# A change to a kernel

A Trainium2 kernel in raw Bass. Each change is traced through the code before it is run; then its result is given, and at the end why.

## The inputs

From the reference program:

~~~python
D_MODEL = 1024
BATCH = 1
SEQ = 256
DEPTH = 1
ATTN_HEADS = 8
ATTN_HEAD_DIM = 64
ATTN_WIDTH = ATTN_HEADS * ATTN_HEAD_DIM
MOBA_BLOCK = 256
MOBA_TOP_K = 3
Q_BLOCK = 128
MLSTM_HEADS = 4
MLSTM_HEAD_DIM = 128
MLSTM_WIDTH = MLSTM_HEADS * MLSTM_HEAD_DIM
MLSTM_CHUNK = 128
CONV_WIDTH = 4
FFN_HIDDEN = -(-8 * D_MODEL // (3 * 256)) * 256
NORM_EPS = 1e-6
IN_SPLITS = (ATTN_WIDTH, ATTN_WIDTH, ATTN_WIDTH,
             MLSTM_WIDTH, MLSTM_WIDTH, MLSTM_WIDTH, MLSTM_WIDTH,
             MLSTM_HEADS, MLSTM_HEADS, D_MODEL, D_MODEL)
IN_WIDTH = sum(IN_SPLITS)
kernel_name = 'hybrid_moba_mlstm_swiglu'
_drawn_inputs = setup_inputs
def setup_inputs(seed: int = 0) -> dict:
    key = jax.random.key(seed)
    ks = jax.random.split(key, 16)
    f32 = jnp.float32
    nrm = lambda k, shp: jax.random.normal(k, shp, f32)
    return {
        'x': nrm(ks[0], (BATCH, SEQ, D_MODEL)),
        'mix_norm_g': 1.0 + 0.02 * nrm(ks[1], (DEPTH, D_MODEL)),
        'w_in': nrm(ks[2], (DEPTH, D_MODEL, IN_WIDTH)) * D_MODEL ** -0.5,
        'conv_qk': nrm(ks[3], (DEPTH, CONV_WIDTH, 2 * MLSTM_WIDTH)) * CONV_WIDTH ** -0.5,
        'b_igate': 0.1 * nrm(ks[4], (DEPTH, MLSTM_HEADS)),
        'b_fgate': jnp.linspace(3.0, 6.0, MLSTM_HEADS, dtype=f32)[None, :] + 0.1 * nrm(ks[5], (DEPTH, MLSTM_HEADS)),
        'mlstm_norm_g': 1.0 + 0.02 * nrm(ks[6], (DEPTH, MLSTM_WIDTH)),
        'w_out_attn': nrm(ks[7], (DEPTH, ATTN_WIDTH, D_MODEL)) * ATTN_WIDTH ** -0.5,
        'w_out_mlstm': nrm(ks[8], (DEPTH, MLSTM_WIDTH, D_MODEL)) * MLSTM_WIDTH ** -0.5,
        'w_o': nrm(ks[9], (DEPTH, D_MODEL, D_MODEL)) * D_MODEL ** -0.5,
        'ffn_norm_g': 1.0 + 0.02 * nrm(ks[10], (DEPTH, D_MODEL)),
        'w_ffn_gate': nrm(ks[11], (DEPTH, D_MODEL, FFN_HIDDEN)) * D_MODEL ** -0.5,
        'w_ffn_up': nrm(ks[12], (DEPTH, D_MODEL, FFN_HIDDEN)) * D_MODEL ** -0.5,
        'w_ffn_down': nrm(ks[13], (DEPTH, FFN_HIDDEN, D_MODEL)) * FFN_HIDDEN ** -0.5,
        'final_norm_g': 1.0 + 0.02 * nrm(ks[14], (D_MODEL,)),
    }
def setup_inputs(seed=0):
    import zlib
    import numpy as np
    out = dict(_drawn_inputs(seed))
    spreads = {}
    factors = {'mix_norm_g': 2.738,
     'b_igate': 64.0,
     'mlstm_norm_g': 5.43,
     'ffn_norm_g': 4.402,
     'final_norm_g': 8.265}
    for name, (base, spread) in spreads.items():
        noise = np.random.default_rng([zlib.crc32(name.encode()), seed]).standard_normal(out[name].shape)
        drawn = base * np.exp(spread * noise) if base else spread * noise
        out[name] = jnp.asarray(drawn.astype(out[name].dtype))
    for name, factor in factors.items():
        out[name] = (out[name] * factor).astype(out[name].dtype)
    return out
~~~

## The kernel

This version passes the check below. Parts that the changes do not touch are left out, as marked.

~~~python
from contextlib import ExitStack
import concourse.bass as bass
from concourse import mybir
ALU = mybir.AluOpType
ACT = mybir.ActivationFunctionType
F32 = mybir.dt.float32
F32R = mybir.dt.float32r
BF16 = mybir.dt.bfloat16
P = 128
S = 256
T = S // P
D = 1024
KT = D // P
H_A, D_A = 8, 64
H_M, D_M = 4, 128
W_A, W_M = H_A * D_A, H_M * D_M
CONV = 4
F = 2816
EPS = 1e-6
MASKED = -1e30
LOWEST = -3.0e38
Q_A, K_A, V_A = 0, W_A, 2 * W_A
Q_M = 3 * W_A
K_M, V_M, O_M = Q_M + W_M, Q_M + 2 * W_M, Q_M + 3 * W_M
I_M = Q_M + 4 * W_M
G_A = I_M + 2 * H_M
G_M = G_A + D
CH = 2048
RAW = 3
RING = 6
BLOCKS = [Q_M, K_M, Q_A, K_A, V_A, V_M, O_M, G_A, G_A + 512, G_M, G_M + 512]
FEATURE_MAJOR = 4
GATES = 7
NB = len(BLOCKS)
C_OUT = 2 * NB
C_WO = C_OUT + 4
C_FFN = C_WO + 4
FG = F // 256
FIRST = 0
QUARTERS = tuple(slice(D // 4 * n, D // 4 * (n + 1)) for n in range(4))
HALVES = (slice(0, D // 2), slice(D // 2, D))
WARM = 23
AHEAD = 4
def slot_of(c):
    return c % RING
def build(nc, x, mix_norm_g, w_in, conv_qk, b_igate, b_fgate, mlstm_norm_g, w_out_attn,
# ... lines 47 to 56 left out
    with ExitStack() as ctx:
        def sb(name, shape, dt=F32):
            return ctx.enter_context(nc.sbuf_tensor(name, shape, dt))
        def sem(name):
            return ctx.enter_context(nc.semaphore(name))
# ... lines 62 to 67 left out
        yT_lo = sb("yT_lo", [P, 8, S], F32R)
# ... lines 69 to 77 left out
        ident = sb("ident", [P, P])
# ... lines 79 to 85 left out
        rcol = sb("rcol", [P, 16])
# ... lines 87 to 113 left out
        wif = yT_hi[:, :, :].rearrange("p f n -> p (f n)")[:, 0:KT * 100].rearrange("p (k n) -> p k n", k=KT)
        row_i, row_f, row_l, row_b = (o_sb[0:H_M, n * S:(n + 1) * S] for n in range(4))
        row_m, row_e = (v_ml[0:H_M, n * S:(n + 1) * S] for n in range(2))
        row_one = w_ml[0:H_M, 0:S]
        wif_pad = w_ml[:, 512:512 + KT * 36].rearrange("p (k n) -> p k n", k=KT)
        wif_raw = w_ml[:, 1024:1024 + KT * 8].rearrange("p (k n) -> p k n", k=KT)
        dist = w_ml[:, 1100:1100 + 384]
        sel = pT[0:36, :, :].rearrange("p e n -> p (e n)")[:, 0:512]
        sel_r = yT_lo[0:36, 0:2, :].rearrange("p f n -> p (f n)")
        m_rows = yT_lo[0:36, 2, :]
        pp = ctx.enter_context(nc.psum_tensor("pp", [P, 4, 512], F32))
        pa = ctx.enter_context(nc.psum_tensor("pa", [P, 4, 512], F32))
        xT = [pa[:, k % 4, k // 4 * S:(k // 4 + 1) * S] for k in range(KT)]
        def score_bank(p, e):
            return pa[:, 2 * (1 - p % 2) + e, :]
        def pT_of(p):
            return (region_a[:, 0:768].rearrange("p (e n) -> p e n", e=2) if p == 1 else pT)
        NUM_BANK = (3, 0, 1, 3)
        def conv_in(ft):
            return pp[:, ft, 0:S] if ft < 4 else k_in[:, ft - 4, :]
# ... lines 134 to 150 left out
        chunk_used = sem("chunk_used")
        ones_set = sem("ones_set")
        pool_step = sem("pool_step")
        ident_set = sem("ident_set")
        wif_zeroed = sem("wif_zeroed")
        sel_set = sem("sel_set")
        sel_r_set = sem("sel_r_set")
        mrow_hi_set = sem("mrow_hi_set")
        mrow_lo_set = sem("mrow_lo_set")
        alibi_set = sem("alibi_set")
        sumsq_done = sem("sumsq_done")
        rstd_done = sem("rstd_done")
        normed = sem("normed")
        squares_warm = sem("squares_warm")
        first_half_loaded = sem("first_half_loaded")
        row_hi = [sem(f"row_hi{k}") for k in range(3)]
        meansq_set = sem("meansq_set")
        quarter_normed = sem("quarter_normed")
        first_half_lo = sem("first_half_lo")
# ... lines 170 to 178 left out
        proj_free = [sem(f"proj_free{s}") for s in range(2)]
# ... lines 180 to 190 left out
        exp_m_done = sem("exp_m_done")
        cols_turned = sem("cols_turned")
        m_spread = sem("m_spread")
        rcol_set = sem("rcol_set")
# ... lines 195 to 197 left out
        w_ready = sem("w_ready")
# ... lines 199 to 254 left out
        def as_source(ap, src):
            return ap.rearrange("p (k n) -> p k n", n=src.shape[-1])
        @block.sync
        def _(sp):
            def load(c, src):
                if c >= RAW:
                    sp.wait_ge(lo_ready, c - RAW + 1)
                if c == RAW:
                    sp.wait_ge(first_half_lo, 1)
                if c == 0:
                    sp.dma_start(as_source(w_raw[:, 0, 0:CH // 2], src), src[:, 0:2]).then_inc(first_half_loaded, 16)
                    sp.dma_start(as_source(w_raw[:, 0, CH // 2:CH], src), src[:, 2:4]).then_inc(chunk_loaded[0], 16)
                else:
                    sp.dma_start(as_source(w_raw[:, c % RAW, :], src), src).then_inc(chunk_loaded[c % RAW], 16)
# ... lines 269 to 307 left out
            def link(ins):
                steps[0] += 1
                ins.then_inc(pool_step, 1)
                pool.wait_ge(pool_step, steps[0])
            def rsqrt(n):
                pool.wait_ge(sumsq_done, 2 * n - 3)
                link(nc.gpsimd.tensor_scalar(meansq[:, n:n + 1], sumsq[:, 2 * n:2 * n + 1], EPS, None, ALU.add))
                pool.wait_ge(sumsq_done, 2 * n - 2)
                link(nc.gpsimd.tensor_tensor(meansq[:, n:n + 1], meansq[:, n:n + 1],
                                             sumsq[:, 2 * n + 1:2 * n + 2], ALU.add))
                nc.gpsimd.tensor_tensor(rstd[:, n:n + 1], meansq[:, n:n + 1], minus_half[:, 0:1],
                                        ALU.pow).then_inc(rstd_done, 1)
# ... lines 320 to 363 left out
            def out_gain(t, h):
                pool.wait_ge(x3_done[2 * t + h], 1)
                nc.gpsimd.tensor_tensor(rb_t[:, t, HALVES[h]], x_t[:, t, HALVES[h]], gain_fin[:, HALVES[h]], ALU.mult
                                        ).then_inc(gained[2 * t + h], 1)
            def out_rsqrt(t):
                pool.wait_ge(x3_meansq_set[t], 1)
                nc.gpsimd.tensor_tensor(rstd[:, 4 + t:5 + t], meansq[:, 4 + t:5 + t], minus_half[:, 0:1],
                                        ALU.pow).then_inc(rstd_done, 1)
# ... lines 372 to 376 left out
        def _(act):
            def split_hi(c):
                act.wait_ge(chunk_loaded[c % RAW], 16 * (c // RAW + 1))
                if c >= RING:
                    act.wait_ge(chunk_used, c - RING + 1)
                nc.scalar.activation(w_hi[:, slot_of(c), :], w_raw[:, c % RAW, :], ACT.Copy).then_inc(hi_ready, 1)
            def square(n, h, wait, value):
                act.wait_ge(wait, value)
                if n > 2 or h:
                    act.wait_ge(sumsq_done, 2 * n + h - 4)
                half = slice(512 * h, 512 * (h + 1))
                nc.scalar.activation(o_sb[:, half], x_t[:, n % 2, half], ACT.Square, scale=D ** -0.5,
                                     accum_out=sumsq[:, 2 * n + h:2 * n + h + 1]).then_inc(sumsq_done, 1)
            def turn_hi(e, t, banks):
                for b in range(2):
                    act.wait_ge(turned, 2 * e + b + 1)
                    nc.scalar.activation(hT_hi[:, 4 * b:4 * b + 4, t * P:(t + 1) * P],
                                         banks[b].rearrange("p (k n) -> p k n", k=4), ACT.Copy).then_inc(hT_hi_set, 1)
            def tap3(n):
                if n < 2:
                    act.wait_ge(chunk_used, 2)
                else:
                    act.wait_ge(k_in_set, n - 1)
                if n == 0:
                    act.wait_ge(vcol_set, 1)
                for ft in (2 * n, 2 * n + 1):
                    col = 4 + 3 * 8 + ft
                    ins = nc.scalar.activation(qk_m[:, ft, :], conv_in(ft), ACT.Copy, scale=vcol[:, col:col + 1])
                ins.then_inc(tap3_done, 1)
            def copy_k_in(h):
                act.wait_ge(chunk_used, 3 + h)
                nc.scalar.activation(k_in[:, 2 * h:2 * h + 2, :], pa[:, 2 * h:2 * h + 2, S:2 * S], ACT.Copy
                                     ).then_inc(k_in_rest, 1)
            def copy_rest(c):
                b, h = divmod(c, 2)
                act.wait_ge(chunk_used, c + 1)
                ft = 4 * (b - 2) + 2 * h
                nc.scalar.activation(qk_a[:, ft:ft + 2, :], pp[:, 2 * h:2 * h + 2, S:2 * S], ACT.Copy
                                     ).then_inc(qk_rest, 1)
            def read_block(b, dst, func):
                for t in range(T):
                    if t == 0:
                        act.wait_ge(tile0_done, b - FEATURE_MAJOR + 1)
                    else:
                        act.wait_ge(chunk_used, 2 * b + 2)
                    nc.scalar.activation(dst(t), pp[:, 2 * (b % 2) + t, :], func).then_inc(proj_free[b % 2], 1)
            def read_gate(b):
                n = b - GATES
                read_block(b, lambda t: (ra_t, rb_t)[n // 2][:, t, 512 * (n % 2):512 * (n % 2 + 1)], ACT.Sigmoid)
            def softmax_exp(p):
                act.wait_ge(nsmax_set, p + 1)
                for e in range(2):
                    for lo, hi, q in ((0, 128, 0), (128, 384, 1)):
                        n = 4 * p + 2 * e + q
                        part = prob[:, p % 2, e, lo:hi]
                        ins = nc.scalar.activation(part, part, ACT.Exp, bias=nsmax[:, n:n + 1],
                                                   scale=D_A ** -0.5, accum_out=ssum[:, n:n + 1])
                ins.then_inc(exp_done, 1)
            def copy_pT(p):
                act.wait_ge(prob_turned, p + 1)
                if p == 0:
                    act.wait_ge(m_spread, 1)
                elif p == 1:
                    act.wait_ge(qk_m_done, H_M)
                else:
                    act.wait_ge(pv_done, (1, 3)[p - 2])
                for e in range(2):
                    ins = nc.scalar.activation(pT_of(p)[:, e, :], score_bank(p, e)[:, 0:384], ACT.Copy)
                ins.then_inc(pT_set, 1)
            def ya_hi(p):
                act.wait_ge(pv_done, p + 1)
                nc.scalar.activation(yT_hi[:, p, :], pa[:, 2, p % 2 * S:(p % 2 + 1) * S], ACT.Copy).then_inc(ya_hi_set, 1)
            def ya_hi_first():
                act.wait_ge(pv_done, 2)
                nc.scalar.activation(yT_hi[:, 0:2, :], pa[:, 0, :].rearrange("p (f n) -> p f n", f=2), ACT.Copy
                                     ).then_inc(ya_hi_set, 2)
            def norm_half1(t):
                act.wait_ge(rstd_done, t + 1)
                nc.scalar.activation(rb_t[:, t, HALVES[1]], x_t[:, t, HALVES[1]], ACT.Copy, scale=rstd[:, t:t + 1]
                                     ).then_inc(half1_normed, 1)
            def xT_hi(k):
                act.wait_ge(turned, k + 1)
                nc.scalar.activation(hT_hi[:, k, :], xT[k], ACT.Copy, scale=gcol[:, k:k + 1]).then_inc(hT_hi_set, 1)
            act.dma_start(gain_rows, mix_norm_g.rearrange("a (k p) -> (a k) p", p=P)).then_inc(gain_loaded, 16)
            act.wait_ge(squares_warm, 1)
# ... lines 462 to 473 left out
            act.wait_ge(first_half_loaded, 16)
            nc.scalar.activation(w_hi[:, 0, 512:1024], w_raw[:, 0, 512:1024], ACT.Copy).then_inc(row_hi[1], 1)
            for k in range(1, 4):
                xT_hi(k)
# ... lines 478 to 482 left out
            for c in range(2, AHEAD):
                split_hi(c)
                if c == 2:
                    act.wait_ge(wif_padded, 2)
                    nc.scalar.activation(wif[:, :, 0:36], wif_pad, ACT.Copy).then_inc(wif_hi_set, 1)
                    nc.scalar.activation(wif[:, :, 36:64], wif_pad[:, :, 4:32], ACT.Copy).then_inc(wif_hi_set, 1)
            for c in range(C_OUT):
                if c == 1:
                    act.wait_ge(sel_set, 1)
                    nc.scalar.activation(sel_r, sel, ACT.Copy).then_inc(sel_r_set, 1)
                    nc.scalar.activation(m_rows, sel[:, 0:S], ACT.Copy, scale=0.0).then_inc(sel_r_set, 1)
                if c == 3:
                    act.wait_ge(scans_done, 1)
                    nc.scalar.activation(m_rows[0:H_M, :], row_m, ACT.Copy).then_inc(mrow_hi_set, 1)
                    nc.scalar.activation(row_e, row_e, ACT.Exp, scale=-1.0).then_inc(exp_m_done, 1)
                    tap3(2)
                if c in (4, 5):
                    for n in ((0, 1, 2), (3,))[c - 4]:
                        act.wait_ge(conv_step, 6 * (n + 1))
                        nc.scalar.activation(qk_m[:, 2 * n:2 * n + 2, :], qk_m[:, 2 * n:2 * n + 2, :],
                                             ACT.Silu).then_inc(silu_done, 1)
                if c == 5:
                    act.wait_ge(m_spread, 1)
                    act.wait_ge(rcol_set, 1)
                    act.wait_ge(alibi_set, 2)
                    for h in range(H_M):
                        neg_m = pa[:, 2 + h // 2, (h % 2) * S:(h % 2 + 1) * S]
                        nc.scalar.activation(wm[:, h, 0:S], neg_m, ACT.Exp, bias=rcol[:, h:h + 1]
                                             ).then_inc(w_exp_done, 1)
                        nc.scalar.activation(wm[:, h, S:384], neg_m[:, 128:256], ACT.Exp,
                                             bias=rcol[:, 4 + h:5 + h]).then_inc(w_exp_done, 1)
                if c == 10:
                    softmax_exp(0)
                    softmax_exp(1)
                if c == 12:
                    copy_pT(0)
                    copy_pT(1)
                if c == 14:
                    ya_hi_first()
                    softmax_exp(2)
                if c == 15:
# ... lines 524 to 539 left out
                if c == 1:
                    tap3(0)
                    tap3(1)
                    act.wait_ge(gate_rows_set, 1)
                    nc.scalar.activation(row_l, row_l, ACT.Exp).then_inc(exp1_done, 1)
                    act.wait_ge(exp1_done, 1)
                    nc.scalar.activation(row_l, row_l, ACT.Ln, bias=1.0).then_inc(log_done, 1)
                elif c == 2:
                    copy_k_in(0)
                    copy_k_in(1)
                elif c == 4:
                    copy_rest(5)
                elif c == 7:
                    copy_rest(7)
                elif c == 9:
                    read_block(4, lambda t: va[:, t], ACT.Copy)
                elif c in (16, 18, 20):
                    read_gate(c // 2 - 1)
                if c == 21:
                    read_gate(NB - 1)
                    for b in range(2):
                        act.wait_ge(ym_turned, b + 1)
                        for f in range(2):
                            h = 2 * b + f
# ... lines 564 to 592 left out
            def hidden(i, g):
                def two(ap):
                    return ap[:, g % 2, :].rearrange("p (f n) -> p f n", f=2)
                act.wait_ge(chunk_used, i * 6 + (C_FFN + 3 * g))
                if i is not FIRST:
                    act.wait_ge(a_lo_set, i * 2 + (g - 1))
                nc.scalar.activation(two(hid), pa[:, 0:2, S:2 * S], ACT.Copy).then_inc(gate_rest, 1)
                act.wait_ge(chunk_used, i * 6 + (C_FFN + 3 * g + 1))
                nc.scalar.activation(two(up_sum), pa[:, 2:4, S:2 * S], ACT.Copy).then_inc(up_rest, 1)
                act.wait_ge(gate_summed, i * 2 + g)
                nc.scalar.activation(hid[:, g % 2, :], hid[:, g % 2, :], ACT.Silu).then_inc(silu_f_done, 1)
# ... lines 604 to 621 left out
            def out_square(n, ready, cols):
                act.wait_ge(ready, 1)
                if n:
                    act.wait_ge(x3_squares, n)
                nc.scalar.activation(o_sb[:, 0:cols.stop - cols.start], x_t[:, n // 2, cols], ACT.Square, scale=D ** -0.5,
                                     accum_out=sumsq[:, 8 + n:9 + n]).then_inc(x3_squares, 1)
            def out_scale(t, h, ready):
                act.wait_ge(gained[2 * t + h], 1)
                act.wait_ge(rstd_done, 5 + t)
                nc.scalar.activation(rb_t[:, t, HALVES[h]], rb_t[:, t, HALVES[h]], ACT.Copy, scale=rstd[:, 4 + t:5 + t]
                                     ).then_inc(ready, 1)
# ... lines 633 to 642 left out
        def _(dve):
            steps = [0]
            def link(ins):
                steps[0] += 1
                ins.then_inc(dve_step, 1)
                dve.wait_ge(dve_step, steps[0])
            def split_lo(c):
                dve.wait_ge(hi_ready, c + 1)
                nc.vector.tensor_tensor(w_lo[:, slot_of(c), :], w_raw[:, c % RAW, :],
                                        w_hi[:, slot_of(c), :].bitcast(F32), ALU.subtract).then_inc(lo_ready, 1)
            def turn_lo(e, t, banks):
                for b, bank in enumerate(banks):
                    dve.wait_ge(hT_hi_set, 2 * e + b + 1)
                    part = (slice(None), slice(4 * b, 4 * b + 4), slice(t * P, (t + 1) * P))
                    nc.vector.tensor_tensor(hT_lo[part], bank.rearrange("p (k n) -> p k n", k=4),
                                            hT_hi[part].bitcast(F32), ALU.subtract).then_inc(hT_lo_set, 1)
            def conv(n):
                dve.wait_ge(tap3_done, n + 1)
                for s in range(1, CONV):
                    for f in range(2):
                        ft = 2 * n + f
                        col = 4 + (CONV - 1 - s) * 8 + ft
                        step = 6 * n + 2 * (s - 1) + f
                        if s > 1:
                            dve.wait_ge(conv_step, step - 1)
                        ins = nc.vector.scalar_tensor_tensor(
                            out=qk_m[:, ft, s:S], in0=conv_in(ft)[:, 0:S - s],
                            scalar=vcol[:, col:col + 1], in1=qk_m[:, ft, s:S], op0=ALU.mult, op1=ALU.add)
                        ins.then_inc(conv_step, 1)
            def k_in_sum(h):
                dve.wait_ge(k_in_rest, h + 1)
                nc.vector.tensor_tensor(k_in[:, 2 * h:2 * h + 2, :], pa[:, 2 * h:2 * h + 2, 0:S],
                                        k_in[:, 2 * h:2 * h + 2, :], ALU.add).then_inc(k_in_set, 1)
            def qk_sum(c):
                b, h = divmod(c, 2)
                dve.wait_ge(qk_rest, c - 3)
                ft = 4 * (b - 2) + 2 * h
                nc.vector.tensor_tensor(qk_a[:, ft:ft + 2, :], pp[:, 2 * h:2 * h + 2, 0:S], qk_a[:, ft:ft + 2, :],
                                        ALU.add).then_inc(proj_free[h], 1)
            def score_w(h):
                dve.wait_ge(qk_m_done, h + 1)
                if h == 0:
                    dve.wait_ge(w_masked, 2)
                nc.vector.scalar_tensor_tensor(out=wm[:, h, :], in0=pa[:, h, 0:384], scalar=D_M ** -0.5,
                                               in1=wm[:, h, :], op0=ALU.mult, op1=ALU.mult).then_inc(w_ready, 1)
            def score_max(p):
                dve.wait_ge(alibi_set, 2)
                if p >= 2:
                    dve.wait_ge(prob_turned, p - 1)
                for e in range(2):
                    dve.wait_ge(scores_done, 2 * p + e + 1)
                    for lo, hi, q in ((0, 128, 0), (128, 384, 1)):
                        n = 4 * p + 2 * e + q
                        ins = nc.vector.tensor_tensor_reduce(
                            out=prob[:, p % 2, e, lo:hi], in0=score_bank(p, e)[:, lo:hi],
                            in1=alibi[:, 2 * p + e, lo:hi], scale=1.0, scalar=LOWEST, op0=ALU.add,
                            op1=ALU.max, accum_out=smax[:, n:n + 1])
                    ins.then_inc(scores_read, 1)
                dve.wait_ge(scores_read, 2 * p + 2)
                nc.vector.tensor_scalar(nsmax[:, 4 * p:4 * p + 4], smax[:, 4 * p:4 * p + 4], -D_A ** -0.5, None,
                                        ALU.mult).then_inc(nsmax_set, 1)
            def prob_scale(p):
                dve.wait_ge(exp_done, p + 1)
                link(nc.vector.reciprocal(sinv[:, 4 * p:4 * p + 4], ssum[:, 4 * p:4 * p + 4]))
                for e in range(2):
                    for lo, hi, q in ((0, 128, 0), (128, 384, 1)):
                        n = 4 * p + 2 * e + q
                        part = prob[:, p % 2, e, lo:hi]
                        ins = nc.vector.tensor_scalar(part, part, sinv[:, n:n + 1], None, ALU.mult)
                ins.then_inc(prob_ready, 1)
            def ya_lo(p):
                dve.wait_ge(ya_hi_set, p + 1)
                nc.vector.tensor_tensor(yT_lo[:, p, :], pa[:, 2, p % 2 * S:(p % 2 + 1) * S], yT_hi[:, p, :].bitcast(F32),
                                        ALU.subtract).then_inc(ya_lo_set, 1)
            def ya_lo_first():
                dve.wait_ge(ya_hi_set, 2)
                nc.vector.tensor_tensor(yT_lo[:, 0:2, :], pa[:, 0, :].rearrange("p (f n) -> p f n", f=2),
                                        yT_hi[:, 0:2, :].bitcast(F32), ALU.subtract).then_inc(ya_lo_set, 2)
            def head_out(h):
                dve.wait_ge(num_done, h + 1)
                if h == 0:
                    dve.wait_ge(proj_free[0], 6)
                both = pa[:, NUM_BANK[h], 0:2 * (D_M + 1)].rearrange("p (t n) -> p t n", t=T)
                link(nc.vector.scalar_tensor_tensor(
                    out=den[:, 2 * h:2 * h + 2], in0=both[:, :, D_M], scalar=-1.0,
                    in1=rcol[:, 8:16].rearrange("p (t h) -> p t h", t=T)[:, :, h], op0=ALU.mult, op1=ALU.max))
                link(nc.vector.tensor_tensor(den[:, 2 * h:2 * h + 2], both[:, :, D_M], den[:, 2 * h:2 * h + 2],
                                             ALU.max))
                link(nc.vector.reciprocal(dinv[:, 2 * h:2 * h + 2], den[:, 2 * h:2 * h + 2]))
                for t in range(T):
                    part = o_t[:, t, h * D_M:(h + 1) * D_M]
                    ins = nc.vector.scalar_tensor_tensor(
# ... lines 735 to 744 left out
            def merge(t, n):
                if t == 0 and n == 0:
                    dve.wait_ge(proj_free[0], 10)
                    dve.wait_ge(proj_free[1], 8)
                if t == 0:
                    dve.wait_ge(mixed, n + 3)
                else:
                    dve.wait_ge(chunk_used, C_OUT + n + 3)
                part = (slice(None), t, slice(512 * n, 512 * (n + 1)))
                link(nc.vector.tensor_tensor(ra_t[part], (pa, pp)[t][:, 2 * n, :], ra_t[part], ALU.mult))
                link(nc.vector.tensor_tensor(rb_t[part], (pa, pp)[t][:, 2 * n + 1, :], rb_t[part], ALU.mult))
                nc.vector.tensor_tensor(ra_t[part], ra_t[part], rb_t[part], ALU.add).then_inc(merged, 1)
            def residual(t, n, bank, done, value, ready):
                half = slice(512 * n, 512 * (n + 1))
                dve.wait_ge(done, value)
                nc.vector.tensor_tensor(x_t[:, t, half], bank, x_t[:, t, half], ALU.add).then_inc(ready, 1)
            def norm(n, gain):
                t = n % 2
                dve.wait_ge(rstd_done, n + 1)
                for h in range(2):
                    half = slice(512 * h, 512 * (h + 1))
                    nc.vector.scalar_tensor_tensor(out=rb_t[:, t, half], in0=x_t[:, t, half],
                                                   scalar=rstd[:, n:n + 1], in1=gain[:, half],
                                                   op0=ALU.mult, op1=ALU.mult).then_inc(normed, 1)
            def xT_lo(k):
                dve.wait_ge(hT_hi_set, k + 1)
                nc.vector.scalar_tensor_tensor(out=hT_lo[:, k, :], in0=xT[k], scalar=gcol[:, k:k + 1],
                                               in1=hT_hi[:, k, :].bitcast(F32), op0=ALU.mult, op1=ALU.subtract
                                               ).then_inc(hT_lo_set, 1)
            for t in range(T):
# ... lines 775 to 779 left out
                nc.vector.tensor_tensor_reduce(
                    out=o_sb[:, 512:1024], in0=x_t[:, t, HALVES[1]], in1=x_t[:, t, HALVES[1]], scale=1.0 / D,
                    scalar=EPS, op0=ALU.mult, op1=ALU.add, accum_out=meansq[:, t:t + 1]).then_inc(square_dve, 1)
                dve.wait_ge(square_act, t + 1)
                dve.wait_ge(square_dve, t + 1)
# ... lines 785 to 807 left out
            nc.vector.tensor_tensor(w_lo[:, 0, 0:CH // 2], w_raw[:, 0, 0:CH // 2],
                                    w_hi[:, 0, 0:CH // 2].bitcast(F32), ALU.subtract).then_inc(first_half_lo, 1)
            dve.wait_ge(row_hi[2], 1)
            dve.wait_ge(hi_ready, 1)
            nc.vector.tensor_tensor(w_lo[:, 0, CH // 2:CH], w_raw[:, 0, CH // 2:CH],
                                    w_hi[:, 0, CH // 2:CH].bitcast(F32), ALU.subtract).then_inc(lo_ready, 1)
            dve.wait_ge(wif_loaded, 16)
            dve.wait_ge(wif_zeroed, 1)
# ... lines 816 to 825 left out
            for c in range(C_OUT):
# ... lines 827 to 835 left out
                if c == 2:
                    dve.wait_ge(log_done, 1)
                    dve.wait_ge(ones_set, 1)
                    link(nc.vector.scalar_tensor_tensor(out=row_f, in0=row_f, scalar=0.0, in1=row_l,
                                                        op0=ALU.min, op1=ALU.subtract))
                    link(nc.vector.tensor_tensor_scan(row_b, row_one, row_f, 0.0, ALU.mult, ALU.add))
                    link(nc.vector.tensor_tensor(row_i, row_i, row_b, ALU.subtract))
                    link(nc.vector.tensor_tensor_scan(row_m, row_one, row_i, 0.0, ALU.mult, ALU.max))
                    nc.vector.tensor_tensor(row_e, row_b, row_m, ALU.add).then_inc(scans_done, 1)
                    dve.wait_ge(mrow_hi_set, 1)
                    dve.wait_ge(sel_r_set, 2)
                    nc.vector.tensor_tensor(m_rows[32:32 + H_M, :], row_m, m_rows[0:H_M, :].bitcast(F32),
                                            ALU.subtract).then_inc(mrow_lo_set, 1)
                    k_in_sum(0)
                    k_in_sum(1)
                if c == 4:
                    qk_sum(5)
                elif c == 5:
                    qk_sum(6)
                if c == 8:
                    for h in range(H_M):
                        score_w(h)
                if c == 10:
                    score_max(0)
                    score_max(1)
                if c == 11:
                    prob_scale(0)
                    prob_scale(1)
                if c == 12:
                    dve.wait_ge(cols_turned, 1)
                    dve.wait_ge(m_spread, 1)
                    nc.vector.memset(vm[:, :, :, D_M:D_M + 1], 1.0).then_inc(v_ml_set, 1)
                    for t in range(T):
                        if t == 0:
                            dve.wait_ge(tile0_done, 2)
                        else:
                            dve.wait_ge(chunk_used, 2 * 5 + 2)
                        nc.vector.tensor_copy(vm[:, t, :, 0:D_M],
                                              pp[:, 2 + t, :].rearrange("p (h n) -> p h n", h=H_M)
                                              ).then_inc(proj_free[1], 1)
                if c == 14:
                    ya_lo_first()
# ... lines 878 to 894 left out
                        for t in range(T):
                            part = o_t[:, t, h * D_M:(h + 1) * D_M]
                            n = 2 * h + t
                            ins = nc.vector.tensor_scalar(part, part, mv[:, n, 0:1], lnr[:, n:n + 1],
                                                          ALU.subtract, ALU.mult)
                    ins.then_inc(y_normed, 1)
                if c == 3:
                    conv(3)
                    dve.wait_ge(cols_turned, 1)
                    nc.vector.tensor_copy(rcol[:, :], pp[:, 1, 0:16]).then_inc(rcol_set, 1)
                split_lo(c + AHEAD)
                if c == 1:
                    conv(0)
                    conv(1)
                elif c == 2:
                    conv(2)
                    qk_sum(4)
                elif c == 7:
                    qk_sum(7)
# ... lines 914 to 951 left out
            first = hid[:, 0, :].rearrange("p (t n) -> p t n", t=T)
            nc.vector.tensor_tensor(first, pa[:, 2:4, 256:512], first, ALU.mult).then_inc(prod_done, 1)
            split_lo(C_FFN + 6)
            dve.wait_ge(a_hi_set, 1)
            nc.vector.tensor_tensor(yT_lo[:, 0:2, :], pp[:, 3, :].rearrange("p (f n) -> p f n", f=2),
                                    yT_hi[:, 0:2, :].bitcast(F32), ALU.subtract).then_inc(a_lo_set, 1)
            split_lo(C_FFN + 7)
            def hidden(i, g):
                def two(ap):
                    return ap[:, g % 2, :].rearrange("p (f n) -> p f n", f=2)
# ... lines 962 to 971 left out
                nc.vector.tensor_tensor(yT_lo[part], hid[:, g % 2, :].rearrange("p (f n) -> p f n", f=2),
                                        yT_hi[part].bitcast(F32), ALU.subtract).then_inc(a_lo_set, 1)
            hidden(FIRST, 1)
            with dve.Fori(1, (FG - 1) // 2) as i:
# ... lines 976 to 985 left out
            def out_meansq(t, squares, first, rest):
                dve.wait_ge(x3_squares, squares)
                nc.vector.scalar_tensor_tensor(out=meansq[:, 4 + t:5 + t], in0=first, scalar=EPS, in1=rest,
                                               op0=ALU.add, op1=ALU.add).then_inc(x3_meansq_set[t], 1)
# ... lines 990 to 1004 left out
            nc.vector.tensor_tensor_reduce(
                out=o_sb[:, 512:512 + D // 4], in0=x_t[last], in1=x_t[last], scale=1.0 / D, scalar=sumsq[:, 10:11],
                op0=ALU.mult, op1=ALU.add, accum_out=meansq[:, 5:6]).then_inc(x3_rest_square, 1)
            dve.wait_ge(x3_rest_square, 1)
            out_meansq(1, 4, sumsq[:, 11:12], meansq[:, 5:6])
# ... lines 1010 to 1016 left out
        def _(pe):
            mm = nc.tensor.matmul
            def all_tiles(c, w_part, x_part, k):
                for f in range(4):
                    o = 512 * (k % 4) + f * P
                    ins = mm(pp[:, f, 0:S], w_part[:, c, o:o + P], x_part[:, k, :],
                             start=(k == 0 and w_part is w_hi and x_part is hT_hi),
                             stop=(k == KT - 1 and w_part is w_lo))
                return ins
            def split_chunk(c, banks):
                s = slot_of(c)
                for f in range(2):
                    if c == 6 and f == 1:
                        pe.wait_ge(rcol_set, 1)
                    w = [slice(k * 256 + f * P, k * 256 + (f + 1) * P) for k in range(KT)]
                    for k in range(KT):
                        mm(banks[:, f, :], w_hi[:, s, w[k]], hT[:, k], start=(k == 0), stop=False)
                    for k in range(KT):
                        ins = mm(banks[:, f, 0:S], w_lo[:, s, w[k]], hT_hi[:, k, :], start=False,
                                 stop=(k == KT - 1))
                return ins
            def token_product(o, aT_hi, aT_lo, k, t, w, s, start, stop):
                tok = slice(t * P, (t + 1) * P)
                mm(o, aT_hi[:, k, tok], w_hi[:, s, w], start=start, stop=False)
                mm(o, aT_lo[:, k, tok], w_hi[:, s, w], start=False, stop=False)
                return mm(o, aT_hi[:, k, tok], w_lo[:, s, w], start=False, stop=stop)
            def turn(src, banks, halves):
                for b, bank in enumerate(banks):
                    pe.wait_ge(normed, halves + b + 1)
                    for k in range(4):
                        n = 4 * b + k
                        ins = nc.tensor.transpose(bank[:, k * P:(k + 1) * P], src[:, n * P:(n + 1) * P], ident[:, :])
                    ins.then_inc(turned, 1)
            pe.wait_ge(ident_set, 1)
            for n in range(WARM):
                if n == WARM // 2:
                    pe.wait_ge(gain_loaded, 16)
                    nc.tensor.transpose(pa[:, 3, 0:KT], gain_rows, ident[0:KT, 0:KT]).then_inc(gain_turned, 1)
                nc.tensor.transpose(pp[:, 0, 0:P], ident[:, :], ident[:, :])
            pe.wait_ge(gcol_set, 1)
            pe.wait_ge(vec_loaded, 32)
            nc.tensor.transpose(pp[:, 1, S:S + 36], vec_rows, ident[0:36, 0:36]).then_inc(vec_turned, 1)
            def turn_x(t, h):
                if h == 1:
                    pe.wait_ge(half1_normed, t + 1)
                elif t == 0:
                    pe.wait_ge(half0_normed, 1)
                for k in range(4 * h, 4 * h + 4):
                    if t == 1 and k in (0, 2):
                        pe.wait_ge(quarter_normed, k // 2 + 1)
                    ins = nc.tensor.transpose(xT[k][:, t * P:(t + 1) * P], rb_t[:, t, k * P:(k + 1) * P], ident[:, :])
                    if t == 1:
                        ins.then_inc(turned, 1)
# ... lines 1070 to 1072 left out
            def gates():
                pe.wait_ge(wif_hi_set, 2)
                pe.wait_ge(wif_lo_set, 1)
                for k in range(KT):
                    mm(pa[0:100, 2, 0:S], wif[:, k, :], hT_hi[:, k, :], start=(k == 0), stop=False)
                    ins = mm(pa[0:100, 2, 0:S], wif[:, k, :], hT_lo[:, k, :], start=False, stop=(k == KT - 1))
                ins.then_inc(gates_done, 1)
            def gate_columns():
                pe.wait_ge(scans_done, 1)
                pe.wait_ge(k_in_set, 2)
                pe.wait_ge(sel_r_set, 2)
                pe.wait_ge(mrow_lo_set, 1)
                for h in range(H_M):
                    ins = mm(pa[:, 2 + h // 2, (h % 2) * S:(h % 2 + 1) * S], sel_r[:, h * P:(h + 1) * P], m_rows,
                             start=True, stop=True)
                ins.then_inc(m_spread, 1)
                pe.wait_ge(exp_m_done, 1)
                pe.wait_ge(proj_free[0], 1)
                for n, row in enumerate((row_i, row_e)):
                    for t in range(T):
                        ins = nc.tensor.transpose(pp[:, 1, 8 * n + 4 * t:8 * n + 4 * t + 4],
                                                  row[:, t * P:(t + 1) * P], ident[0:H_M, 0:H_M])
                ins.then_inc(cols_turned, 1)
            def mlstm_scores(h):
                if h == 0:
                    pe.wait_ge(silu_done, 4)
                    pe.wait_ge(rcol_set, 1)
                    pe.wait_ge(w_exp_done, 2 * H_M)
                q, k = qk_m[:, h, :], qk_m[:, H_M + h, :]
                mm(pa[:, h, 0:S], k[:, 0:P], q, start=True, stop=True)
                mm(pa[:, h, S:384], k[:, P:S], q[:, P:S], start=True, stop=True).then_inc(qk_m_done, 1)
            def scores(p):
                if p == 0:
                    pe.wait_ge(w_ready, H_M)
                    pe.wait_ge(proj_free[0], 2)
                    pe.wait_ge(proj_free[1], 2)
                if p == 2:
                    pe.wait_ge(pT_set, 1)
                if p == 3:
                    pe.wait_ge(ya_lo_set, 2)
                for e in range(2):
                    half = slice(e * D_A, (e + 1) * D_A)
                    q, k = qk_a[half, p, :], qk_a[half, 4 + p, :]
                    mm(score_bank(p, e)[:, 0:P], q[:, 0:P], k[:, 0:P], start=True, stop=True)
                    mm(score_bank(p, e)[:, P:384], q[:, P:S], k, start=True, stop=True).then_inc(scores_done, 1)
            def prob_turn(p):
                pe.wait_ge(prob_ready, p + 1)
                pe.wait_ge(scores_read, 2 * p + 2)
                for e in range(2):
                    for n in range(3):
                        ins = nc.tensor.transpose(score_bank(p, e)[:, n * P:(n + 1) * P],
                                                  prob[:, p % 2, e, n * P:(n + 1) * P], ident[:, :])
                ins.then_inc(prob_turned, 1)
            def pv(p):
                pe.wait_ge(pT_set, max(p + 1, 2))
                if p == 0:
                    pe.wait_ge(proj_free[0], 4)
                elif p == 3:
                    pe.wait_ge(ya_lo_set, 3)
# ... lines 1132 to 1138 left out
            def numerators(h):
                if h == 0:
                    pe.wait_ge(w_ready, H_M)
                    pe.wait_ge(v_ml_set, 1)
                    pe.wait_ge(proj_free[1], 4)
                elif h == 3:
                    pe.wait_ge(num_read, 1)
# ... lines 1146 to 1149 left out
                mm(bank[:, n:2 * n], wm[:, h, P:S], vm[:, 0, h, :], start=True, stop=False)
                mm(bank[:, n:2 * n], wm[:, h, S:384], vm[:, 1, h, :], start=False, stop=True).then_inc(num_done, 1)
            def ym_turn():
                pe.wait_ge(y_normed, 1)
                for b in range(2):
                    for f in range(2):
                        for t in range(T):
                            h = 2 * b + f
                            ins = nc.tensor.transpose(pa[:, 1 + 2 * b, f * S + t * P:f * S + (t + 1) * P],
                                                      o_t[:, t, h * D_M:(h + 1) * D_M], ident[:, :])
                    ins.then_inc(ym_turned, 1)
            for c in range(C_OUT):
# ... lines 1162 to 1187 left out
                elif b < FEATURE_MAJOR:
                    if b == 2:
                        pe.wait_ge(conv_step, 6 * (h + 1))
                    else:
                        pe.wait_ge(proj_free[h], 1)
                    split_chunk(c, pp[:, 2 * h:2 * h + 2, :]).then_inc(chunk_used, 1)
                else:
                    for t in range(T):
                        if h == 0 and b < 6:
                            pe.wait_ge(proj_free[b % 2], 2)
                        elif h == 0:
                            pe.wait_ge(proj_free[b % 2], 2 * (b // 2 - 1) - 1 + t)
                        for k in range(4):
                            ins = token_product(pp[:, 2 * (b % 2) + t, :], hT_hi, hT_lo, 4 * h + k, t,
# ... lines 1202 to 1205 left out
                    ins.then_inc(chunk_used, 1)
                if c == 1:
                    gates()
                elif c == 5:
                    gate_columns()
                elif c == 7:
                    for h in range(H_M):
                        mlstm_scores(h)
                elif c == 9:
                    scores(0)
                    scores(1)
                elif c == 11:
                    prob_turn(0)
                    prob_turn(1)
                elif c == 13:
                    pv(0)
                    pv(1)
                    scores(2)
                elif c == 15:
# ... lines 1225 to 1234 left out
            def turn_merged(t, banks):
                for n, bank in enumerate(banks):
                    pe.wait_ge(merged, 2 * t + n + 1)
                    for k in range(4):
                        part = ra_t[:, t, 512 * n + k * P:512 * n + (k + 1) * P]
                        ins = nc.tensor.transpose(bank[:, k * P:(k + 1) * P], part, ident[:, :])
                    ins.then_inc(turned, 1)
            for m, t in ((0, 0), (0, 1), (1, 0), (1, 1)):
# ... lines 1243 to 1245 left out
                elif m == 0:
                    ym_turn()
                    pe.wait_ge(proj_free[0], 10)
                    pe.wait_ge(proj_free[1], 8)
                elif t == 0:
                    pe.wait_ge(ym_lo_set, 2)
# ... lines 1252 to 1293 left out
            def down(a, s, t, k, start, stop):
                for n in range(2):
                    ins = token_product(pp[:, 2 * t + n, :], yT_hi, yT_lo, 2 * a + k, t,
                                        slice(1024 * k + 512 * n, 1024 * k + 512 * (n + 1)), s, start, stop)
                return ins
# ... lines 1299 to 1340 left out
_INS = ['x', 'mix_norm_g', 'w_in', 'conv_qk', 'b_igate', 'b_fgate', 'mlstm_norm_g', 'w_out_attn',
        'w_out_mlstm', 'w_o', 'ffn_norm_g', 'w_ffn_gate', 'w_ffn_up', 'w_ffn_down', 'final_norm_g']
def kernel(**inputs):
# ... lines 1344 to 1348 left out
    for name in _INS:
        a = np.ascontiguousarray(inputs[name])
        arrays[f"in_{name}"] = a
        args.append(nc.dram_tensor(f"in_{name}", a.shape, mybir.dt.from_np(a.dtype), kind="ExternalInput").ap())
    args.append(nc.dram_tensor("out_x", (1, S, D), F32, kind="ExternalOutput").ap())
# ... lines 1354 to 1356 left out
~~~

## The check

Each version is built for the chip and then run in the instruction-level simulator with its race detector on. The run must end, and the outputs must be finite and agree with the reference within bounds. A version can fail by a data race, a semaphore race, a deadlock, NaN or inf, wrong values, a read of memory that it has not written, or a refusal by the build. The simulator fills memory that was never written with NaN and refuses most reads of bytes that still belong to an earlier tile.

## Change 1, to the kernel above

~~~diff
--- before.py
+++ after.py
@@ -120,7 +120,8 @@
         dist = w_ml[:, 1100:1100 + 384]
         sel = pT[0:36, :, :].rearrange("p e n -> p (e n)")[:, 0:512]
         sel_r = yT_lo[0:36, 0:2, :].rearrange("p f n -> p (f n)")
-        m_rows = yT_lo[0:36, 2, :]
+        sel_cols = sel_r.rearrange("p (h n) -> p h n", h=H_M)[:, :, 0]
+        m_rows, i_rows, e_rows = (yT_lo[0:36, n, :] for n in (2, 3, 4))
         pp = ctx.enter_context(nc.psum_tensor("pp", [P, 4, 512], F32))
         pa = ctx.enter_context(nc.psum_tensor("pa", [P, 4, 512], F32))
         xT = [pa[:, k % 4, k // 4 * S:(k // 4 + 1) * S] for k in range(KT)]
@@ -157,6 +158,11 @@
         sel_r_set = sem("sel_r_set")
         mrow_hi_set = sem("mrow_hi_set")
         mrow_lo_set = sem("mrow_lo_set")
+        irow_hi_set = sem("irow_hi_set")
+        irow_lo_set = sem("irow_lo_set")
+        erow_hi_set = sem("erow_hi_set")
+        erow_lo_set = sem("erow_lo_set")
+        e_cols_turned = sem("e_cols_turned")
         alibi_set = sem("alibi_set")
         sumsq_done = sem("sumsq_done")
         rstd_done = sem("rstd_done")
@@ -490,11 +496,14 @@
                 if c == 1:
                     act.wait_ge(sel_set, 1)
                     nc.scalar.activation(sel_r, sel, ACT.Copy).then_inc(sel_r_set, 1)
-                    nc.scalar.activation(m_rows, sel[:, 0:S], ACT.Copy, scale=0.0).then_inc(sel_r_set, 1)
+                    nc.scalar.activation(yT_lo[0:36, 2:4, :], sel.rearrange("p (f n) -> p f n", f=2), ACT.Copy,
+                                         scale=0.0).then_inc(sel_r_set, 1)
+                    nc.scalar.activation(e_rows, sel[:, 0:S], ACT.Copy, scale=0.0).then_inc(sel_r_set, 1)
                 if c == 3:
                     act.wait_ge(scans_done, 1)
+                    act.wait_ge(sel_r_set, 3)
                     nc.scalar.activation(m_rows[0:H_M, :], row_m, ACT.Copy).then_inc(mrow_hi_set, 1)
-                    nc.scalar.activation(row_e, row_e, ACT.Exp, scale=-1.0).then_inc(exp_m_done, 1)
+                    nc.scalar.activation(i_rows[0:H_M, :], row_i, ACT.Copy).then_inc(irow_hi_set, 1)
                     tap3(2)
                 if c in (4, 5):
                     for n in ((0, 1, 2), (3,))[c - 4]:
@@ -511,6 +520,7 @@
                                              ).then_inc(w_exp_done, 1)
                         nc.scalar.activation(wm[:, h, S:384], neg_m[:, 128:256], ACT.Exp,
                                              bias=rcol[:, 4 + h:5 + h]).then_inc(w_exp_done, 1)
+                    nc.scalar.activation(row_e, row_e, ACT.Exp, scale=-1.0).then_inc(exp_m_done, 1)
                 if c == 10:
                     softmax_exp(0)
                     softmax_exp(1)
@@ -551,6 +561,8 @@
                     copy_rest(5)
                 elif c == 7:
                     copy_rest(7)
+                    act.wait_ge(exp_m_done, 1)
+                    nc.scalar.activation(e_rows[0:H_M, :], row_e, ACT.Copy).then_inc(erow_hi_set, 1)
                 elif c == 9:
                     read_block(4, lambda t: va[:, t], ACT.Copy)
                 elif c in (16, 18, 20):
@@ -722,6 +734,7 @@
                 dve.wait_ge(num_done, h + 1)
                 if h == 0:
                     dve.wait_ge(proj_free[0], 6)
+                    dve.wait_ge(rcol_set, 2)
                 both = pa[:, NUM_BANK[h], 0:2 * (D_M + 1)].rearrange("p (t n) -> p t n", t=T)
                 link(nc.vector.scalar_tensor_tensor(
                     out=den[:, 2 * h:2 * h + 2], in0=both[:, :, D_M], scalar=-1.0,
@@ -843,9 +856,12 @@
                     link(nc.vector.tensor_tensor_scan(row_m, row_one, row_i, 0.0, ALU.mult, ALU.max))
                     nc.vector.tensor_tensor(row_e, row_b, row_m, ALU.add).then_inc(scans_done, 1)
                     dve.wait_ge(mrow_hi_set, 1)
-                    dve.wait_ge(sel_r_set, 2)
+                    dve.wait_ge(sel_r_set, 3)
                     nc.vector.tensor_tensor(m_rows[32:32 + H_M, :], row_m, m_rows[0:H_M, :].bitcast(F32),
                                             ALU.subtract).then_inc(mrow_lo_set, 1)
+                    dve.wait_ge(irow_hi_set, 1)
+                    nc.vector.tensor_tensor(i_rows[32:32 + H_M, :], row_i, i_rows[0:H_M, :].bitcast(F32),
+                                            ALU.subtract).then_inc(irow_lo_set, 1)
                     k_in_sum(0)
                     k_in_sum(1)
                 if c == 4:
@@ -855,9 +871,15 @@
                 if c == 8:
                     for h in range(H_M):
                         score_w(h)
+                    dve.wait_ge(erow_hi_set, 1)
+                    nc.vector.tensor_tensor(e_rows[32:32 + H_M, :], row_e, e_rows[0:H_M, :].bitcast(F32),
+                                            ALU.subtract).then_inc(erow_lo_set, 1)
                 if c == 10:
                     score_max(0)
                     score_max(1)
+                    dve.wait_ge(e_cols_turned, 1)
+                    nc.vector.tensor_scalar(rcol[:, 8:16], pa[:, 0, 384:392], -1.0, None, ALU.mult
+                                            ).then_inc(rcol_set, 1)
                 if c == 11:
                     prob_scale(0)
                     prob_scale(1)
@@ -901,7 +923,7 @@
                 if c == 3:
                     conv(3)
                     dve.wait_ge(cols_turned, 1)
-                    nc.vector.tensor_copy(rcol[:, :], pp[:, 1, 0:16]).then_inc(rcol_set, 1)
+                    nc.vector.tensor_scalar(rcol[:, 0:8], pa[:, 0, 0:8], -1.0, None, ALU.mult).then_inc(rcol_set, 1)
                 split_lo(c + AHEAD)
                 if c == 1:
                     conv(0)
@@ -1026,8 +1048,6 @@
             def split_chunk(c, banks):
                 s = slot_of(c)
                 for f in range(2):
-                    if c == 6 and f == 1:
-                        pe.wait_ge(rcol_set, 1)
                     w = [slice(k * 256 + f * P, k * 256 + (f + 1) * P) for k in range(KT)]
                     for k in range(KT):
                         mm(banks[:, f, :], w_hi[:, s, w[k]], hT[:, k], start=(k == 0), stop=False)
@@ -1080,19 +1100,23 @@
             def gate_columns():
                 pe.wait_ge(scans_done, 1)
                 pe.wait_ge(k_in_set, 2)
-                pe.wait_ge(sel_r_set, 2)
+                pe.wait_ge(sel_r_set, 3)
                 pe.wait_ge(mrow_lo_set, 1)
                 for h in range(H_M):
                     ins = mm(pa[:, 2 + h // 2, (h % 2) * S:(h % 2 + 1) * S], sel_r[:, h * P:(h + 1) * P], m_rows,
                              start=True, stop=True)
                 ins.then_inc(m_spread, 1)
-                pe.wait_ge(exp_m_done, 1)
-                pe.wait_ge(proj_free[0], 1)
-                for n, row in enumerate((row_i, row_e)):
-                    for t in range(T):
-                        ins = nc.tensor.transpose(pp[:, 1, 8 * n + 4 * t:8 * n + 4 * t + 4],
-                                                  row[:, t * P:(t + 1) * P], ident[0:H_M, 0:H_M])
+                pe.wait_ge(irow_lo_set, 1)
+                for t in range(T):
+                    ins = mm(pa[:, 0, 4 * t:4 * t + 4], i_rows[:, t * P:(t + 1) * P], sel_cols, start=True, stop=True)
                 ins.then_inc(cols_turned, 1)
+            def denominator_columns():
+                pe.wait_ge(w_ready, H_M)
+                pe.wait_ge(erow_lo_set, 1)
+                for t in range(T):
+                    ins = mm(pa[:, 0, 384 + 4 * t:384 + 4 * t + 4], e_rows[:, t * P:(t + 1) * P], sel_cols,
+                             start=True, stop=True)
+                ins.then_inc(e_cols_turned, 1)
             def mlstm_scores(h):
                 if h == 0:
                     pe.wait_ge(silu_done, 4)
@@ -1212,6 +1236,7 @@
                     for h in range(H_M):
                         mlstm_scores(h)
                 elif c == 9:
+                    denominator_columns()
                     scores(0)
                     scores(1)
                 elif c == 11:
~~~

### Trace

1. The hunks in order.
 - `sel_cols` is a [36, 4] view of `sel_r` with step 128. `i_rows` and `e_rows` are new rows 3 and 4 of `yT_lo`.
 - Five new semaphores: `irow_hi_set`, `irow_lo_set`, `erow_hi_set`, `erow_lo_set`, `e_cols_turned`.
 - ScalarE c==1: rows 2:4 and row 4 are zeroed, so `sel_r_set` reaches 3. At c==3 there is a wait for 3, then `i_rows` is filled; the Exp of `row_e` moves to c==5, after the `wm` exponentials. At c==7 `e_rows[0:4]` is filled.
 - VectorE: `head_out` waits `rcol_set` 2. At c==2 the low part of `i_rows`; at c==8 that of `e_rows`; at c==10 `rcol[:, 8:16]` from `pa` bank 0 columns 384:392; at c==3 `rcol[:, 0:8]` from `pa` bank 0 columns 0:8.
 - TensorE: the `rcol_set` wait in `split_chunk` goes. `gate_columns` uses matmuls into `pa` bank 0 in place of transposes into `pp` bank 1, and loses the waits on `exp_m_done` and `proj_free[0]`. `denominator_columns` runs at c==9.

2. Shapes. `sel_r` is [36, 512]; "(h n)" with h=4 gives n=128, and index 0 leaves [36, 4]. The stationary `i_rows[:, t*P:(t+1)*P]` is [36, 128], so the output is [128, 4], matching `pa[:, 0, 4*t:4*t+4]`. Both operands are F32R, and contraction runs over 36 partitions starting at 0. The moving step of 128 elements lies inside the partition's row. The Trainium skill names no float32r rule against a 4-column strided moving operand; that point remains a residual build risk.

3. Sign and column order. The existing code uses `sel_r` times `m_rows` as `neg_m`, added to bias `rcol[:, h:h+1]`, so the selecting entries must be -1, in rows h and 32+h. The column product is then -(hi+lo) of `row_i`, and `tensor_scalar(..., -1.0, None, ALU.mult)` restores i. The old index was 8n+4t+h; the new ones are 4t+h in columns 0:8 and 8+4t+h in 8:16. `head_out` views 8:16 as "(t h)", which agrees. Hi plus lo keeps nearly all fp32 bits. The filling of `sel` itself is left out.

4. Are all 36 rows written before TensorE reads? `yT_lo[0:36, 2:4, :]` receives 36x512 zeros from `sel`, all of which the preceding `sel_r` copy already read. `e_rows` gets 36x256 zeros. Rows 0:4 are overwritten after `act.wait_ge(sel_r_set, 3)`, so the two ScalarE writes are ordered. Rows 32:36 come from VectorE after `dve.wait_ge(sel_r_set, 3)` and the matching hi semaphore. TensorE waits `sel_r_set` 3 and `irow_lo_set` or `erow_lo_set`. Every byte has a writer, and stays finite provided `sel` is finite.

5. `row_e` through its new life. VectorE writes it with `scans_done`. ScalarE waited that at c==3 and takes the Exp in place at c==5, incrementing `exp_m_done`. At c==7 it waits `exp_m_done` 1 before copying, so the read after write on one engine is closed by a semaphore. VectorE at c==8 waits `erow_hi_set`, which follows both. `row_e` lies in `v_ml`; if `vm` is its view, the memset at c==12 overwrites it. The ScalarE reader is complete by `erow_hi_set`, and the VectorE reader raises `erow_lo_set`, which TensorE waits for before the matmuls that raise `e_cols_turned`, on which VectorE waits at c==10, before the memset. TensorE no longer reads the row at all, so the old `cols_turned` guard loses nothing.

6. `row_i` in `o_sb`: its readers are now ScalarE at c==3 and VectorE at c==2. TensorE passes `irow_lo_set` before leaving c==5, so anything gated by later chunks comes after both. The `exp_m_done` wait removed from TensorE covered only the transposes of `row_e`, which went with it.

7. PSUM bank 0 at `gate_columns`. Earlier contents are the K block. `pe.wait_ge(k_in_set, 2)` means VectorE finished both sums, and each sum waited `k_in_rest`, so ScalarE is done too. ScalarE then reads banks 2 and 3 through `neg_m`; these are different banks from bank 0. VectorE reads columns 0:8 after `cols_turned`. The next writer of bank 0 is `mlstm_scores(0)`, which waits `rcol_set` 1. The two matmuls each have `start=True`; per the Trainium skill's PSUM page, that clears bits and leaves the data, so the t=0 columns survive t=1.

8. Does removing the wait in `split_chunk` expose `pp` bank 1? The waited reader was the `rcol` copy from `pp[:, 1, 0:16]`. That copy now reads `pa`, and nothing writes the columns into `pp`. Chunk 6 still waits `proj_free[0]` 1 before overwriting banks 0 and 1.

9. Bank 0 at `denominator_columns`. `pe.wait_ge(w_ready, H_M)` shows `score_w(0)`, a reader of columns 0:384, complete. TensorE then writes 384:392. `scores(1)` writes `score_bank(1, 0)` = `pa[:, 0]`, columns 0:384 only, so 384:392 hold their data. Could VectorE's read of 384:392 collide with that write? `score_max(1)` waits `scores_done` 4, the last of them, before the read is issued. The next write of bank 0 is `prob_turn(1)`, which waits `prob_ready` 2, raised by VectorE in c==11, behind the `rcol` read. VectorE is a strict FIFO, and `prob_scale` passes linked waits between. `softmax_exp` touches SBUF only. No collision appears.

10. Counts of `rcol_set`: c==3 makes 1, c==10 makes 2, both from VectorE. Waits for 1 (ScalarE c==5, TensorE c==7) precede anything needing 8:16. `head_out` waits 2 at h==0. The second write touches 8:16 only, so bias reads of 0:8 are undisturbed.

11. Deadlock, front part. VectorE c==2 waits `mrow_hi_set`, then `irow_hi_set`; ScalarE issues both before `tap3(2)`, which needs `k_in_set` from VectorE. ScalarE's c==2 `copy_k_in` precedes them. TensorE at c==5 needs `irow_lo_set`, `mrow_lo_set` and `k_in_set`, all from VectorE c==2. VectorE c==3 then gets `cols_turned`, and ScalarE c==5 gets `rcol_set` 1. No cycle.

12. Deadlock, back part. ScalarE c==7 waits `chunk_used` 8, its own `exp_m_done`, then gives `erow_hi_set`. VectorE c==8 waits `qk_m_done` 4 (TensorE c==7) and `erow_hi_set`, then gives `erow_lo_set`, before its own `split_lo(12)`. TensorE c==9 needs chunks 8 and 9, whose low parts VectorE made at c==4 and c==5. VectorE c==10 waits `e_cols_turned`, issued before `scores(0)`. No cycle on the printed lines.

13. Other users of `yT_lo` rows 0 to 4: `ya_lo_first` writes rows 0:2 after `ya_hi_set` 2, which follows `pv_done`; `pv` sits behind `denominator_columns` on TensorE. Rows 2 onward are written later still. Any alias of rows 3 and 4 in left-out lines cannot be judged.

14. Operand legality: ScalarE copies SBUF to SBUF; VectorE takes one PSUM input; the subtractions have both SBUF inputs starting at partition 0 and write at 32, as the quadrant rule asks. GpSimd gains nothing.

15. Forecast: no fault is established. The riskiest new access is VectorE's late read of `pa[:, 0, 384:392]`, closed by `scores_done` before it and `prob_ready` 2 after it. Residual doubt is the strided float32r operand and unseen aliases; a pass is expected.

Verdict before the run: it passes the check (chance of passing: 77 in 100).

### Result

The version passed the check. It also gave the right result on a Trainium2 chip.

## Why change 1 passed

A near version failed with a data race:

~~~text
PsumBankConflict: PSUM bank conflict (core 0): PE WRITE(pa) and the earlier PE WRITE(pa) both use PSUM bank 5, partitions 0-31, and nothing orders them: the earlier instruction is PE instruction #409 and engine PE is only synchronized with PE instructions through #359. PSUM collision: two Tensor Engine matmuls from different row tiles (stationary operands at SBUF partitions 0 and 64, tiling mode 64x128) write the same PSUM bank quadrant (partitions 0-127 and 0-127) without ordering. The PE array runs different row tiles of one tiling mode concurrently; on trn2 this is NRT error 1004 (PSUM_COLLISION) at 4 or more fp32 columns per matmul and silently wrong sums at 1-2 columns.
[cut]
~~~

From that version to this one:

~~~diff
--- before.py
+++ after.py
@@ -879,5 +879,5 @@
                     score_max(1)
                     dve.wait_ge(e_cols_turned, 1)
-                    nc.vector.tensor_scalar(rcol[:, 8:16], pa[:, 1, 384:392], -1.0, None, ALU.mult
+                    nc.vector.tensor_scalar(rcol[:, 8:16], pa[:, 0, 384:392], -1.0, None, ALU.mult
                                             ).then_inc(rcol_set, 1)
                 if c == 11:
@@ -1115,5 +1115,5 @@
                 pe.wait_ge(erow_lo_set, 1)
                 for t in range(T):
-                    ins = mm(pa[:, 1, 384 + 4 * t:384 + 4 * t + 4], e_rows[:, t * P:(t + 1) * P], sel_cols,
+                    ins = mm(pa[:, 0, 384 + 4 * t:384 + 4 * t + 4], e_rows[:, t * P:(t + 1) * P], sel_cols,
                              start=True, stop=True)
                 ins.then_inc(e_cols_turned, 1)
~~~

The fragile place is `pa` bank 0, written by the `denominator_columns` matmuls and soon after by `scores(1)`. No wait on TensorE orders them: `scores(1)` has none, and those of `scores(0)` between them, on `w_ready` and `proj_free`, are met by work that does not follow the denominator matmuls, so they must be safe by position alone.

`e_rows` and `sel_cols` span partitions 0 to 35, likely the 64-row tile at partition 0. In `scores`, `half = slice(e * D_A, (e + 1) * D_A)` puts e = 0 at partitions 0 to 63 and e = 1 at 64 to 127. `score_bank(1, 0)` is `pa[:, 0, :]` and `score_bank(1, 1)` is `pa[:, 1, :]`. The deciding rule is on the PSUM skill page: different row tiles may not access one PSUM bank at the same time, and software must order them. With `pa[:, 0, 384 + 4 * t:384 + 4 * t + 4]`, the next writer, `scores(1)` with e = 0, uses the same row tile, where queue order is enough.

The near version wrote `pa[:, 1, 384 + 4 * t:384 + 4 * t + 4]`. Four `pp` banks precede `pa`, so that is PSUM bank 5. The message names stationary operands at partitions 0 and 64 in that bank; the pair is likely a denominator matmul (#409) and a `scores(1)` matmul with e = 1. `scores(0)` uses banks 2 and 3 of `pa`.

The trace in hindsight. The forecast was right, but the decisive danger was not tested. Step 9 picked the correct place, `scores(1)` following `denominator_columns` in `pa` bank 0, and asked only whether VectorE's read collides and whether columns 384:392 survive. It never compared row tiles of two TensorE writes, and step 2's "36 partitions starting at 0" was not carried into that comparison.

The pass settles step 2's doubt about the strided float32r operand for the build and this run, and the chip result agrees. Steps 3 and 4 rested on the left-out filling of `sel`, and step 13 on unseen aliases; the correct output supports them.

To carry over. When a change adds a TensorE matmul with a short contraction into a PSUM bank, compare the start partition of its stationary operand with those of the TensorE writers of that bank, before and after it, that no wait or explicit drain separates from it. Different row tiles of one tiling mode that write the same PSUM bank quadrant need a wait or an explicit drain between them, even on disjoint columns.
